# A change to a kernel

A Trainium2 kernel in raw Bass. Each change is traced through the code before it is run; then its result is given, and at the end why.

## The inputs

From the reference program:

~~~python
D_MODEL = 1024
BATCH = 1
SEQ = 256
DEPTH = 1
CHUNK = 64
GMLP_BLOCK = 128
GMLP_GROUPS = 4
GMLP_WIDTH = D_MODEL
GMLP_GROUP_DIM = GMLP_WIDTH // GMLP_GROUPS
SB_HEADS = 16
SB_HEAD_DIM = 64
SB_WIDTH = SB_HEADS * SB_HEAD_DIM
SB_QBLOCK = 128
D_FF = 2816
N_BRANCHES = 2
D_IN = 2 * GMLP_WIDTH + 3 * SB_WIDTH + N_BRANCHES * D_MODEL
EPS = 1e-6
DEPTH_2 = 2
N_HEADS = 16
HEAD_DIM = D_MODEL // N_HEADS
D_FF_2 = 4 * D_MODEL
N_A_LAYERS = DEPTH_2 // 2
N_B_LAYERS = DEPTH_2 - N_A_LAYERS
MOBA_BLOCK = 256
MOBA_TOPK = 3
MOBA_Q_CHUNK = 16
FOX_Q_BLOCK = 128
RMS_EPS = 1e-6
NEG_INF = -1e30
_drawn_inputs = setup_inputs
def setup_inputs(seed=0):
    out = dict(first_inputs(seed))
    for name, value in second_inputs(seed + 1).items():
        if name != "x":
            out[name + "_2"] = value
    return out
def setup_inputs(seed=0):
    import zlib
    import numpy as np
    out = dict(_drawn_inputs(seed))
    spreads = {}
    factors = {'b_gate': 5.164,
     'gmlp_ln_g': 4.17,
     'gmlp_ln_b': 3.738,
     'ff2_norm': 2.975,
     'attn_norm_2': 8.0,
     'kv_norm_2': 8.0,
     'mlp_norm_2': 3.553,
     'final_norm_2': 2.854}
    for name, (base, spread) in spreads.items():
        noise = np.random.default_rng([zlib.crc32(name.encode()), seed]).standard_normal(out[name].shape)
        drawn = base * np.exp(spread * noise) if base else spread * noise
        out[name] = __import__('jax').numpy.asarray(drawn.astype(out[name].dtype))
    for name, factor in factors.items():
        out[name] = (out[name] * factor).astype(out[name].dtype)
    return out
~~~

## The kernel

This version passes the check below. Parts that the changes do not touch are left out, as marked.

~~~python
from contextlib import ExitStack
import numpy as np
import concourse.bass as bass
from concourse import mybir
from concourse.alu_op_type import AluOpType as ALU
ACT = mybir.ActivationFunctionType
F32 = mybir.dt.float32
F32R = mybir.dt.float32r
BF16 = mybir.dt.bfloat16
I32 = mybir.dt.int32
AX_X = mybir.AxisListType.X
ds = bass.ds
P = 128
D = 1024
KT = D // P
TOK = 2
S = TOK * P
HEADS = 16
DH = 64
PAIRS = HEADS // 2
FF = 2816
FFC = 256
MLPC = 512
N_FF = FF // FFC
N_MLP = 4 * D // MLPC
GROUPS = 4
GD = D // GROUPS
CHUNK = 64
EPS = 1e-6
NEG = -1e30
FAR = 1e33
RING = 8
RAW = 4
WIDE = 1024
AHEAD = 4
PROJ_SEMS = lambda chunks: {"pj_done": 2 * chunks}
TR = lambda sets: {"tr_ready": 4, "tr_hi": 8 * sets, "tr_lo": 8 * sets}
STAT = {"ms_done": 2, "rms_done": 2, "rstd_done": 2}
def ff_sems(n):
    return {"up_done": 3 * n, "g_done": 4 * n, "nrm_done": 2 * n, "act_done": n, "h_done": n, "ht_hi": n, "ht_lo": n,
            "diag_done": 1, "rbc_ready": 1, "rbc_done": 1, "x_done": 4, "units": RING * n}
def mlp_sems(n):
    return {"up_done": 3 * n, "g_done": 4 * n, "h_done": 2 * n, "ht_hi": 2 * n, "ht_lo": 2 * n, "x_done": 4,
            "units": RING * n}
def att_sems(extra):
    return {"diag_done": 1, "rbc_ready": 1, "rbc_done": 1, "vall_done": 4, "v_done": PAIRS, "qt_done": PAIRS,
            "kt_done": PAIRS, "z_ready": HEADS, "r_ready": HEADS, "w_done": HEADS, "y_ready": PAIRS,
            "y_hi": PAIRS, "y_lo": PAIRS, "units": RING + 4 * PAIRS, **extra}
STICK = {"abs_done": HEADS, "exp_done": HEADS, "ln_done": HEADS, "sp_done": HEADS, "spm_done": HEADS,
         "wm_done": HEADS}
SOFT = {"sm_done": HEADS, "max_done": HEADS, "p_done": HEADS, "rs_done": HEADS, "pn_done": HEADS}
PHASES = [
    ("turn_ff1", TR(1)), ("stat_ff1", STAT), ("ff1", ff_sems(N_FF)),
# ... lines 54 to 57 left out
    ("turn_ff2", TR(1)), ("stat_ff2", STAT), ("ff2", ff_sems(N_FF)),
# ... lines 59 to 61 left out
    ("turn_mlp0", TR(1)), ("stat_mlp0", STAT), ("mlp0", mlp_sems(N_MLP)),
    ("turn_fox", TR(2)), ("stat_fox", STAT), ("fox", att_sems(SOFT)),
    ("w_o1", {"units": 8, "x_done": 4}),
    ("turn_mlp1", TR(1)), ("stat_mlp1", STAT), ("mlp1", mlp_sems(N_MLP)),
    ("final2", {**STAT, "x_done": 2}),
]
def begins():
    now, at = {}, {}
    for name, adds in PHASES:
        at[name] = dict(now)
        for key, n in adds.items():
            now[key] = now.get(key, 0) + n
    at["end"] = now
    return at
AT = begins()
UNITS = AT["end"]["units"]
def at(phase, key):
    return AT[phase].get(key, 0)
# ... lines 80 to 93 left out
UNIT = unit_shapes()
def landed_value(c, i):
    def upto(u):
        return sum(16 * UNIT[v][1] for v in range(u % RAW, u + 1, RAW))
    if isinstance(i, int) and i == 0:
        return upto(c)
    return upto(c) + (upto(c + RING) - upto(c)) * i
def two_blocks(nc, x_in, ff1_norm, ff1_w_gate, ff1_w_up, ff1_w_down, mix_norm, w_in, b_gate, gmlp_ln_g,
# ... lines 102 to 105 left out
    with ctx:
        def sb(name, shape, dt=F32, scope=ctx):
            return scope.enter_context(nc.sbuf_tensor(name, shape, dt))
        def sem(name):
            return ctx.enter_context(nc.semaphore(name))
# ... lines 111 to 115 left out
        xt = sb("xt", [P, KT, 2, S], F32R)
        xt_hi, xt_lo = xt[:, :, 0, :], xt[:, :, 1, :]
        yt_hi = sb("yt_hi", [P, KT, S], F32R)
        yt_lo = sb("yt_lo", [P, KT, S], F32R)
        ht_hi = sb("ht_hi", [P, 4, S], F32R)
        ht_lo = sb("ht_lo", [P, 4, S], F32R)
        work = [sb(f"work{n}", [P, 2, 512]) for n in range(3)]
        ws = side[:, 0, 0:GROUPS * P].rearrange("p (g s) -> p g s", g=GROUPS)
# ... lines 124 to 127 left out
        ident = sb("ident", [P, P])
# ... lines 129 to 132 left out
        gain_rows = sb("gain_rows", [P, P])
        gain = sb("gain", [P, 88])
        diag = work[1][:, :, 0:P]
        rbc = sb("rbc", [P, S])
# ... lines 137 to 173 left out
        bank = [ctx.enter_context(nc.psum_tensor(f"bank{n}", [P, 512], F32)) for n in range(8)]
        up_bank, t_bank = bank[4:8], bank[6:8]
        q_bank, k_bank, y_bank, rbc_bank = bank[0], bank[1], bank[3], bank[4]
# ... lines 177 to 190 left out
        def tiles(w):
            return w.rearrange("(k p) n -> p k n", p=P)
        win, wba, wbb, wout = (tiles(w[0]) for w in (w_in, w_branch_a, w_branch_b, w_out))
        qkv_moba = [tiles(moba_w_qkv_2[0])[:, :, n * D:(n + 1) * D] for n in range(3)]
        kv = tiles(w_kv_2)
        qkv_fox = [tiles(fox_w_q_2[0]), kv[:, :, 0:D], kv[:, :, D:2 * D]]
        qkv_stick = [win[:, :, (2 + n) * D:(3 + n) * D] for n in range(3)]
        wo = [tiles(w_o_2[n]) for n in range(2)]
        def turn_banks(phase):
            return bank[0:2] if phase in ("turn_ff1", "turn_ff2", "turn_mlp0", "turn_mlp1") else t_bank
        def flat(v):
            return v.rearrange("p a b -> p (a b)")
        def consumed(eng, c, i=0):
            eng.wait_ge(s["used"], RING + c + 1 + RING * i)
        block = ctx.enter_context(nc.Block())
        @block.sync
        def _(sp):
            def room(c, i):
                sp.wait_ge(s["lo_ready"], RING + c - RAW + 1 + RING * i)
            def send(c, i, dst, src):
                sp.dma_start(dst, src).then_inc(landed[c % RAW], 16)
            def slot(c, k, w):
                return raw[:, c % RAW, 0:w].rearrange("p (k n) -> p k n", k=k)
            def small_loads():
                rows = [mix_norm[0:1], ff2_norm[0:1], attn_norm_2[0:1], attn_norm_2[1:2],
                        mlp_norm_2[0:1], mlp_norm_2[1:2], kv_norm_2.rearrange("(a n) -> a n", a=1)]
                for n, g in enumerate(rows):
                    sp.dma_start(gain_rows[8 * n + 8:8 * n + 16, :], g.rearrange("a (k p) -> (a k) p", p=P))\
                        .then_inc(s["rows_in"], 16)
                sp.dma_start(gain_rows[64:68, :], gmlp_b_s[0]).then_inc(s["rows_in"], 16)
                sp.dma_start(gain_rows[68:76, :], final_norm.rearrange("(k p) -> k p", p=P))\
                    .then_inc(s["rows_in"], 16)
                sp.dma_start(ws, gmlp_w_s[0].rearrange("g t s -> t g s")).then_inc(s["ws_in"], 16)
            def ff_units(phase, w_gate, w_up, w_down, after_first=None):
                b = at(phase, "units")
                wg, wu, wd = tiles(w_gate[0]), tiles(w_up[0]), tiles(w_down[0])
                def gate_up(c, i, chunk):
                    for j in range(4):
                        room(c + j, i)
                        for half, w in enumerate((wg, wu)):
                            send(c + j, i, slot(c + j, 2, 1024)[:, :, half * FFC:(half + 1) * FFC],
                                 w[:, 2 * j:2 * j + 2, ds(chunk * FFC, FFC)])
                def down(c, i, chunk):
                    for j in range(4):
                        room(c + j, i)
                        send(c + j, i, slot(c + j, 1, 512),
                             wd[:, ds(2 * chunk + j % 2, 1), (j // 2) * 512:(j // 2) * 512 + 512])
# ... lines 238 to 244 left out
            def mlp_units(phase, w_up, w_down):
                b = at(phase, "units")
                wu, wd = tiles(w_up), tiles(w_down)
                def up(c, i, chunk):
                    for j in range(4):
                        room(c + j, i)
                        send(c + j, i, slot(c + j, 2, 1024), wu[:, 2 * j:2 * j + 2, ds(chunk * MLPC, MLPC)])
                def down(c, i, chunk):
                    for j in range(4):
                        room(c + j, i)
                        send(c + j, i, slot(c + j, 2, 1024),
                             wd[:, ds(4 * chunk + 2 * (j % 2), 2), (j // 2) * 512:(j // 2) * 512 + 512])
# ... lines 257 to 263 left out
                def pair(c, i, pr):
                    for n, w in enumerate((q_w, k_w)):
                        for j in range(2):
                            u = c + 2 * n + j
                            room(u, i)
                            send(u, i, slot(u, 4, 512), w[:, 4 * j:4 * j + 4, ds(pr * P, P)])
# ... lines 270 to 278 left out
                def body(i, first):
                    for e in range(2):
                        for j in range(4):
                            c = b + 4 * e + j
                            room(c, i)
                            if n > 1 and e == 0 and j == 0:
                                sp.sem_inc(s["sp_turns"], 1)
                            send(c, i, slot(c, 2, 1024), w[:, 2 * j:2 * j + 2, ds(first + 512 * e, 512)])
# ... lines 287 to 312 left out
            def const(ins, name="const_done"):
                ins.then_inc(s[name], 1)
                count["n"] += 1
                pool.wait_ge(s[name], count["n"])
# ... lines 317 to 335 left out
            def causal(buf, h):
                v = buf[:, h, 0:512].rearrange("p (b t) -> p b t", b=2)[:, :, 0:P]
                return pool.affine_select(out=v, in_=v, compare_op=ALU.is_gt, fill=0.0, base=0,
                                          pattern=[[0, 2], [1, P]], channel_multiplier=-1)
# ... lines 340 to 358 left out
            def pairs(phase):
                for e in range(2):
                    pair(phase, e, e, False)
                for i in range(1, PAIRS // 2):
                    for e in range(2):
                        pair(phase, 2 * i + e, e, True)
            def normalized(phase, n):
                pool.wait_ge(s["rbc_done"], at(phase, "rbc_done") + 1)
                by_token = rbc[:].unsqueeze(1).broadcast_to([P, 2, S])
                for m in range(n):
                    for part in range(2):
                        pool.wait_ge(s["g_done"], at(phase, "g_done") + 4 * m + 2 * part + 2)
                        pool.tensor_tensor(work[1][:, part, :].rearrange("p (a b) -> p a b", a=2),
                                           work[0][:, part, :].rearrange("p (a b) -> p a b", a=2), by_token,
                                           ALU.mult).then_inc(s["nrm_done"], 1)
# ... lines 374 to 409 left out
        def _(act):
# ... lines 411 to 414 left out
            def hi(c, i=0):
                if c >= UNITS:
                    return
                w = UNIT[c][0]
                act.wait_ge(landed[c % RAW], landed_value(c, i))
                act.wait_ge(s["used"], c + 1 + RING * i)
                act.activation(w_hi[:, c % RING, 0:w], raw[:, c % RAW, 0:w], ACT.Copy).then_inc(s["hi_ready"], 1)
            def stat(phase, ready=None):
                act.preload_act_table_set("sqrt_and_others")
                for tok in range(TOK):
                    if ready is None:
                        act.wait_ge(s["x_done"], at(phase, "x_done"))
                    elif tok == 0:
                        ready()
                    act.activation(work[2][:].rearrange("p a b -> p (a b)"), x[:, tok, :], ACT.Square,
                                   scale=1.0 / 32.0, accum_out=ms[:, tok:tok + 1]).then_inc(s["ms_done"], 1)
                    act.wait_ge(s["ms_done"], at(phase, "ms_done") + tok + 1)
                    act.activation(rms[:, tok:tok + 1], ms[:, tok:tok + 1], ACT.Sqrt, bias=eps[:])\
                        .then_inc(s["rms_done"], 1)
            def turned(phase, half, sets):
                banks = turn_banks(phase)
                for b in range(2):
                    act.wait_ge(s["tr_ready"], at(phase, "tr_ready") + 2 * half + b + 1)
                    for k in range(4 * half + 2 * b, 4 * half + 2 * b + 2):
                        for dst, g in sets:
                            src = banks[b][:, (k % 2) * S:(k % 2 + 1) * S]
                            scale = 1.0 if g is None else gain[:, 8 * g + k:8 * g + k + 1]
                            act.activation(dst[:, k, :], src, ACT.Copy, scale=scale).then_inc(s["tr_hi"], 1)
            def ffn(phase, n, stats):
                b, gated = at(phase, "units"), phase in ("ff1", "ff2")
                parts = 1 if gated else 2
                def chunk(c, m, before=lambda: None):
                    hi(c + 4)
                    hi(c + 5)
                    before()
                    hi(c + 6)
                    hi(c + 7)
                    if gated:
                        if m == 0:
                            act.wait_ge(s["rbc_ready"], at(phase, "rbc_ready") + 1)
                            act.activation(rbc[:], bank[0][:, 0:S], ACT.Copy).then_inc(s["rbc_done"], 1)
                        act.wait_ge(s["nrm_done"], at(phase, "nrm_done") + 2 * m + 1)
                        act.activation(work[2][:, 0, :], work[1][:, 0, :], ACT.Silu).then_inc(s["act_done"], 1)
                    hi(c + 8)
                    hi(c + 9)
                    if m:
                        consumed(act, c + 3)
                    for t in range(parts):
                        act.wait_ge(s["h_done"], at(phase, "h_done") + parts * m + t + 1)
                        src = work[2][:, 1, :] if gated else work[1][:, t, :]
                        act.activation(flat(ht_hi[:, 2 * t:2 * t + 2, :]), src, ACT.Copy).then_inc(s["ht_hi"], 1)
                    hi(c + 10)
                    hi(c + 11)
                chunk(b, 0, stats)
                for m in range(1, n):
                    chunk(b + RING * m, m)
            def attention(phase, soft, turn_b, stats):
# ... lines 472 to 474 left out
                def values(e):
                    consumed(act, b + 4 * e + 3)
                    for tok in range(TOK):
                        act.activation(side[:, tok, e * 512:(e + 1) * 512], bank[2 * e + tok][:], ACT.Copy,
                                       scale=rstd[:, tok:tok + 1]).then_inc(s["vall_done"], 1)
# ... lines 480 to 500 left out
                def second_part(pr, e):
                    for h in range(2):
                        act.wait_ge(s["r_ready"], hp + 2 * pr + h + 1)
                        src = t_bank[h] if soft else bank[4 + 2 * e + h]
                        act.activation(work[2][:, h, 0:3 * P], src[:, 0:3 * P], ACT.Copy if soft else ACT.Exp)\
                            .then_inc(s["w_done"], 1)
                def y_part(pr):
                    act.wait_ge(s["y_ready"], at(phase, "y_ready") + pr + 1)
                    act.activation(yt_hi[:, ds(pr, 1), :], y_bank[:, 0:S], ACT.Copy).then_inc(s["y_hi"], 1)
                def cycle(c, i, pr, e):
                    hi(c, i)
                    hi(c + 1, i)
                    second_part(pr, e)
                    hi(c + 2, i)
                    first_part(pr + 1, 1 - e)
                    hi(c + 3, i)
                    y_part(pr)
# ... lines 518 to 531 left out
                act.wait_ge(s["rbc_ready"], at(phase, "rbc_ready") + 1)
                act.activation(rbc[:], rbc_bank[:, 0:S], ACT.Copy).then_inc(s["rbc_done"], 1)
                hi(b + 12)
                hi(b + 13)
# ... lines 536 to 553 left out
                def body(i):
                    for e in range(2):
                        for j in range(4):
                            hi(b + 4 * e + AHEAD + j, i)
                        if evac:
                            evac(2 * i + e, e, b + 4 * e + 3, i)
# ... lines 560 to 570 left out
            def gelu(m, e, c, i):
                for tok in range(TOK):
                    consumed(act, c, i)
                    act.activation(a_uv[:, tok, ds(m * 512, 512)], bank[2 * e + tok][:], ACT.Gelu,
                                   scale=rstd[:, tok:tok + 1])\
                        .then_inc(s["pj_done"], 1)
            def sigmoid(m, e, c, i):
                for tok in range(TOK):
                    act.wait_ge(s["pj_done"], at("gates", "pj_done") + 2 * m + tok + 1)
                    g = gates[:, tok, ds(m * 512, 512)]
                    act.activation(g, g, ACT.Sigmoid).then_inc(s["gate_done"], 1)
            def w_o(phase, sets, next_turn):
                b = at(phase, "units")
                for u in range(AHEAD, AHEAD + 6):
                    hi(b + u)
                turned(next_turn, 0, sets)
                hi(b + 10)
                hi(b + 11)
# ... lines 589 to 623 left out
            def two_stats():
                stat("stat_final1")
                stat("stat_moba")
# ... lines 627 to 639 left out
            for half in range(2):
                for tok in range(TOK):
                    act.wait_ge(s["x_done"], at("mlp1", "x_done") + 2 * half + tok + 1)
                    dst = (ms_half if half == 0 else ms)[:, tok:tok + 1]
                    act.activation(work[2][:, tok, :], x[:, tok, half * 512:(half + 1) * 512], ACT.Square,
# ... lines 645 to 656 left out
        def _(dve):
            def lo(c, i=0):
                if c >= UNITS:
                    return
                w = UNIT[c][0]
                dve.wait_ge(s["hi_ready"], c + 1 + RING * i)
                dve.tensor_tensor(w_lo[:, c % RING, 0:w], raw[:, c % RAW, 0:w],
                                  w_hi[:, c % RING, 0:w].bitcast(F32), ALU.subtract).then_inc(s["lo_ready"], 1)
            def root(phase, dst=rstd):
                for tok in range(TOK):
                    dve.wait_ge(s["rms_done"], at(phase, "rms_done") + tok + 1)
                    dve.reciprocal(dst[:, tok:tok + 1], rms[:, tok:tok + 1]).then_inc(s["rstd_done"], 1)
            def final(phase):
                for tok in range(TOK):
                    dve.wait_ge(s["rms_done"], at(phase, "rms_done") + tok + 1)
                    dve.reciprocal(rstd_f[:, tok:tok + 1], rms[:, tok:tok + 1]).then_inc(s["rstd_done"], 1)
                    dve.wait_ge(s["rstd_done"], at(phase, "rstd_done") + tok + 1)
                    dve.scalar_tensor_tensor(x[:, tok, :], x[:, tok, :], rstd_f[:, tok:tok + 1], row_gain[:],
                                             ALU.mult, ALU.mult).then_inc(s["x_done"], 1)
            def turned(phase, half, sets):
                banks = turn_banks(phase)
# ... lines 678 to 689 left out
            def ffn(phase, n, stats):
                b, gated = at(phase, "units"), phase in ("ff1", "ff2")
                def chunk(c, m, before=lambda: None):
                    lo(c + 4)
                    lo(c + 5)
                    before()
                    lo(c + 6)
                    for q in range(4):
                        if q < 3:
                            dve.wait_ge(s["up_done"], at(phase, "up_done") + 3 * m + q + 1)
                        else:
                            consumed(dve, b + 3 if m == 0 else c - 1)
                        dve.tensor_reduce(work[0][:, q // 2, (q % 2) * S:(q % 2 + 1) * S],
                                          up_bank[q][:].rearrange("p (a b) -> p b a", a=2), AX_X, ALU.add)\
                            .then_inc(s["g_done"], 1)
                    lo(c + 7)
                    if gated:
                        dve.wait_ge(s["act_done"], at(phase, "act_done") + m + 1)
                        dve.wait_ge(s["nrm_done"], at(phase, "nrm_done") + 2 * m + 2)
                        dve.tensor_tensor(work[2][:, 1, :], work[2][:, 0, :], work[1][:, 1, :], ALU.mult)\
                            .then_inc(s["h_done"], 1)
                    else:
                        for t in range(2):
                            dve.wait_ge(s["g_done"], at(phase, "g_done") + 4 * m + 2 * t + 2)
                            dve.scalar_tensor_tensor(work[1][:, t, :], work[0][:, t, :], 0.0, work[0][:, t, :],
                                                     ALU.max, ALU.mult).then_inc(s["h_done"], 1)
                    lo(c + 8)
                    lo(c + 9)
                    for t in range(1 if gated else 2):
                        dve.wait_ge(s["ht_hi"], at(phase, "ht_hi") + (m if gated else 2 * m + t) + 1)
                        dve.tensor_tensor(flat(ht_lo[:, 2 * t:2 * t + 2, :]),
                                          work[2][:, 1, :] if gated else work[1][:, t, :],
                                          flat(ht_hi[:, 2 * t:2 * t + 2, :]).bitcast(F32), ALU.subtract)\
                            .then_inc(s["ht_lo"], 1)
                    lo(c + 10)
                    lo(c + 11)
                chunk(b, 0, stats)
                for m in range(1, n):
                    chunk(b + RING * m, m)
            def diagonal(phase):
                dve.wait_ge(s["rstd_done"], at(phase, "rstd_done"))
                for tok in range(TOK):
                    ins = dve.tensor_scalar(diag[:, tok, :], ident[:], rstd[:, tok:tok + 1], None, ALU.mult)
                ins.then_inc(s["diag_done"], 1)
            def squared_root(phase):
                root(phase)
                dve.wait_ge(s["rstd_done"], at(phase, "rstd_done") + 2)
                dve.tensor_tensor(rstd_sq[:], rstd[:], rstd[:], ALU.mult).then_inc(s["rsq_done"], 1)
            def add_half(phase, scale, half, last_unit):
                consumed(dve, last_unit)
                for tok in range(TOK):
                    v = x[:, tok, half * 512:(half + 1) * 512]
                    by = rstd_sq[:, tok:tok + 1] if scale is None else scale
                    dve.scalar_tensor_tensor(v, bank[2 * half + tok][:], by, v, ALU.mult, ALU.add)\
                        .then_inc(s["x_done"], 1)
            def ffn_end(phase, scale, between):
                b = at(phase, "units") + dict(PHASES)[phase]["units"]
                add_half(phase, scale, 0, b - 3)
                between()
                add_half(phase, scale, 1, b - 1)
            def attention(phase, kind, turn_b, stats):
# ... lines 751 to 753 left out
                def q_evac(c, i, e):
                    consumed(dve, c + 1, i)
                    dve.scalar_tensor_tensor(qt[:, e, :], q_bank[:, 0:S], float(DH) ** -0.5, rbc[:],
                                             ALU.mult, ALU.mult).then_inc(s["qt_done"], 1)
                def k_evac(c, i, e):
                    consumed(dve, c + 3, i)
                    dve.tensor_tensor(kt[:, e, :], k_bank[:, 0:S], rbc[:], ALU.mult).then_inc(s["kt_done"], 1)
                def first_part(pr):
                    if kind == "stick":
                        return
                    for h in range(2):
                        dve.wait_ge(s["z_ready"], hp + 2 * pr + h + 1)
                        a, z = work[0][:, h, 0:3 * P], bank[4 + h][:, 0:3 * P]
                        if kind == "moba":
                            dve.scalar_tensor_tensor(a, dist[:], nslope[:, ds(2 * pr + h, 1)], z,
                                                     ALU.mult, ALU.add).then_inc(s["sm_done"], 1)
                        else:
                            dve.scalar_tensor_tensor(a[:, 0:P], z[:, 0:P], cn[:, 0, ds(2 * pr + h, 1)],
# ... lines 772 to 795 left out
                def y_part(pr):
                    dve.wait_ge(s["y_hi"], at(phase, "y_hi") + pr + 1)
                    dve.tensor_tensor(yt_lo[:, ds(pr, 1), :], y_bank[:, 0:S],
                                      yt_hi[:, ds(pr, 1), :].bitcast(F32), ALU.subtract).then_inc(s["y_lo"], 1)
                def cycle(c, i, pr, e, project=True):
                    for u in range(3):
                        lo(c + u, i)
                    first_part(pr + 1)
                    lo(c + 3, i)
                    second_part(pr + 1, 1 - e)
                    y_part(pr)
                    if project:
                        q_evac(c, i, e)
                        k_evac(c, i, e)
# ... lines 810 to 847 left out
            def chunks(phase, evac=None):
                b, n = at(phase, "units"), dict(PHASES)[phase]["units"] // RING
                def body(b, i, m0):
                    for e in range(2):
                        for j in range(4):
                            lo(b + 4 * e + AHEAD + j, i)
                        if evac:
                            evac(m0 + e, e, b + 4 * e + 3, i)
                if n > 1:
                    for i in range(0, n - 1):
                        body(b, i, 2 * i)
                body(b + RING * (n - 1), 0, 2 * (n - 1))
            def gate_bias(m, e, c, i):
                for tok in range(TOK):
                    consumed(dve, c, i)
                    g = gates[:, tok, ds(m * 512, 512)]
                    dve.scalar_tensor_tensor(g, bank[2 * e + tok][:], rstd[:, tok:tok + 1], g,
                                             ALU.mult, ALU.add).then_inc(s["pj_done"], 1)
            def gated(phase, half):
                def evac(m, e, c, i):
                    for tok in range(TOK):
                        consumed(dve, c, i)
                        g = gates[:, tok, half * D + m * 512:half * D + (m + 1) * 512]
                        v = side[:, tok, m * 512:(m + 1) * 512]
                        if half:
                            dve.tensor_tensor(v, bank[2 * e + tok][:], g, ALU.mult).then_inc(s["pj_done"], 1)
                        else:
                            t = work[1][:, tok, :]
                            dve.tensor_tensor(t, bank[2 * e + tok][:], g, ALU.mult).then_inc(s["pj_done"], 1)
                            dve.wait_ge(s["pj_done"], at(phase, "pj_done") + 2 * m + tok + 1)
                            dve.tensor_tensor(v, v, t, ALU.add).then_inc(s["m_done"], 1)
                return evac
            def w_o(phase, between):
                b = at(phase, "units")
                for u in range(4, 8):
                    lo(b + u)
                add_half(phase, 1.0, 0, b + 3)
                for u in (8, 9):
                    lo(b + u)
                between()
                for u in (10, 11):
                    lo(b + u)
                add_half(phase, 1.0, 1, b + 7)
            dve.sem_inc(s["lo_ready"], RING)
            dve.wait_ge(s["gain_ready"], 1)
            dve.tensor_copy(gain[:, 0:8], bank[2][:, 0:8]).then_inc(s["gain_cols"], 1)
            dve.wait_ge(s["gain_cols"], 1)
            turned("turn_ff1", 0, [(xt_lo, xt_hi, 0)])
            lo(0)
            turned("turn_ff1", 1, [(xt_lo, xt_hi, 0)])
            for u in range(1, AHEAD):
                lo(u)
            def first_stats():
                root("stat_ff1")
                diagonal("ff1")
                dve.wait_ge(s["gain_ready"], 2)
                dve.tensor_copy(gain[:, 8:76], bank[2][:, 8:76]).then_inc(s["gain_cols"], 1)
                dve.wait_ge(s["ws_ready"], 1)
                w3 = bank[3][:].rearrange("p (g t) -> p g t", g=GROUPS)
                dve.memset(wst[CHUNK:P, :, 0:CHUNK], 0.0)
                dve.tensor_copy(wst[0:CHUNK, :, :], w3[0:CHUNK, :, :])
                dve.tensor_copy(wst[CHUNK:P, :, CHUNK:P], w3[CHUNK:P, :, CHUNK:P]).then_inc(s["wst_done"], 1)
                dve.wait_ge(s["gain_cols"], 2)
                dve.tensor_tensor(gain[:, 80:88], gain[:, 68:76], gain[:, 24:32], ALU.mult).then_inc(s["gain_prod"], 1)
            ffn("ff1", N_FF, first_stats)
            ffn_end("ff1", 0.5, lambda: turned("turn_mix", 0, [(xt_lo, xt_hi, 1)]))
# ... lines 914 to 933 left out
            for n in range(TOK * GROUPS):
# ... lines 935 to 938 left out
                dve.scalar_tensor_tensor(u, bank[4 + 2 * tok + g // 2][:, (g % 2) * GD:(g % 2 + 1) * GD],
                                         gain[:, 64 + g:65 + g], u, ALU.add, ALU.mult).then_inc(s["ya_done"], 1)
            dve.wait_ge(s["gate_done"], 8)
            b = at("branch_b", "units")
# ... lines 943 to 976 left out
            def ff2_stats():
                root("stat_ff2")
                diagonal("ff2")
            ffn("ff2", N_FF, ff2_stats)
            ffn_end("ff2", 0.5, lambda: turned("turn_moba", 0, [(xt_lo, xt_hi, 10)]))
            def two_roots():
                dve.wait_ge(s["gain_in2"], 16)
                final("stat_final1")
                root("stat_moba")
                dve.wait_ge(s["rstd_done"], at("moba", "rstd_done"))
                dve.tensor_tensor(rstd[:], rstd[:], rstd_f[:], ALU.mult).then_inc(s["rprod_done"], 1)
            dve.wait_ge(s["const2_done"], 8 + HEADS)
            attention("moba", "moba", lambda: turned("turn_moba", 1, [(xt_lo, xt_hi, 10)]), two_roots)
# ... lines 990 to 995 left out
            dve.wait_ge(s["wf_hi_done"], 1)
            dve.tensor_tensor(wf_lo[:], wf[:], wf_hi[:].bitcast(F32), ALU.subtract).then_inc(s["wf_lo_done"], 1)
            attention("fox", "fox", lambda: turned("turn_fox", 1, fox_sets), lambda: root("stat_fox"))
            w_o("w_o1", lambda: turned("turn_mlp1", 0, [(xt_lo, xt_hi, 6)]))
# ... lines 1000 to 1006 left out
        def _(pe):
            def ready(c, i=0):
                pe.wait_ge(s["lo_ready"], RING + c + 1 + RING * i)
            def three(dst, a, b, first, last):
                for n, (p, q) in enumerate(((a[1], b[0]), (a[0], b[0]), (a[0], b[1]))):
                    ins = pe.matmul(dst, p, q, start=first and n == 0, stop=last and n == 2)
                return ins
            def slot(c, k, w):
                return [buf[:, c % RING, 0:w].rearrange("p (k n) -> p k n", k=k) for buf in (w_hi, w_lo)]
            def part(pairs, k, cols):
                return [buf[:, k, cols] for buf in pairs]
            def tok_cols(tok):
                return slice(tok * P, (tok + 1) * P)
            def turn(phase, src, half, sets=1, wait=None):
                if half:
                    pe.wait_ge(s["tr_lo"], at(phase, "tr_lo") + 4 * sets)
                wait(half)
                banks = turn_banks(phase)
                for b in range(2):
                    for k in range(4 * half + 2 * b, 4 * half + 2 * b + 2):
                        for tok in range(TOK):
                            o = (k % 2) * S + tok * P
                            ins = pe.transpose(banks[b][:, o:o + P], src[:, tok, k * P:(k + 1) * P], ident[:])
                    ins.then_inc(s["tr_ready"], 1)
            def turn_x(phase, half, before, sets=1):
                turn(phase, x, half, sets,
                     lambda half: pe.wait_ge(s["x_done"], at(before, "x_done") + 2 * half + 2))
            def rows_times(c, i, banks, src, js=range(4), first_wait=None, hooks={}):
                for j in js:
                    if j in hooks:
                        hooks[j]()
                    ready(c + j, i)
                    if first_wait:
                        first_wait(j)
                    w = slot(c + j, 2, 1024)
                    for k in (2 * j, 2 * j + 1):
                        for tok in range(TOK):
                            ins = three(banks[tok][:], part(src, k, tok_cols(tok)), [v[:, k % 2, :] for v in w],
                                        k == 0, k == KT - 1)
                    ins.then_inc(s["used"], 1)
            def stationary(phase, sets=1):
                return lambda j: pe.wait_ge(s["tr_lo"], at(phase, "tr_lo") + sets * (2 * j + 2))
            def token_rows(phase):
                pe.wait_ge(s["diag_done"], at(phase, "diag_done") + 1)
                dst = bank[0] if phase in ("ff1", "ff2") else rbc_bank
                for tok in range(TOK):
                    ins = pe.matmul(dst[:, tok * P:(tok + 1) * P], ones[:], diag[:, tok, :], start=True, stop=True)
                ins.then_inc(s["rbc_ready"], 1)
            def ffn(phase, turn_phase, n, start, end, third=lambda: None, opening=lambda: None):
                b, gated = at(phase, "units"), phase in ("ff1", "ff2")
                tiles_in = 2 if gated else 4
                parts = 1 if gated else 2
                def up(c, m, first_wait=None, hooks={}):
                    for j in range(4):
                        if j in hooks:
                            hooks[j]()
                        ready(c + j)
                        if first_wait:
                            first_wait(j)
                        w_h, w_l = slot(c + j, 2, 1024)
                        for q in range(4):
                            if j == 0 and m:
                                pe.wait_ge(s["g_done"], at(phase, "g_done") + 4 * (m - 1) + q + 1)
                            cols = slice(q * P, (q + 1) * P)
                            for k in (2 * j, 2 * j + 1):
                                pe.matmul(up_bank[q][:, 0:S], w_l[:, k % 2, cols], xt_hi[:, k, :],
                                          start=k == 0, stop=False, skip_group_check=True)
                                ins = pe.matmul(up_bank[q][:], w_h[:, k % 2, cols], flat(xt[:, k, :, :]),
                                                start=False, stop=k == KT - 1, skip_group_check=True)
                            if j == 3 and q < 3:
                                ins.then_inc(s["up_done"], 1)
                        ins.then_inc(s["used"], 1)
                def down(c, m, last):
                    for j in range(4):
                        if last and j == 3:
                            end()
                        ready(c + j)
                        if j == 0:
                            pe.wait_ge(s["ht_lo"], at(phase, "ht_lo") + parts * (m + 1))
                        half, n_k = j // 2, tiles_in // 2
                        w = slot(c + j, n_k, n_k * 512)
                        for k in range(n_k):
                            row = (j % 2) * n_k + k
                            for tok in range(TOK):
                                ins = three(bank[2 * half + tok][:], part((ht_hi, ht_lo), row, tok_cols(tok)),
                                            [v[:, k, :] for v in w], m == 0 and row == 0,
                                            last and row == tiles_in - 1)
                        ins.then_inc(s["used"], 1)
                up(b, 0, stationary(turn_phase), {1: start, 2: third})
                if gated:
                    token_rows(phase)
                for m in range(n - 1):
                    up(b + RING * m + 4, m + 1)
                    if m == 0:
                        if gated:
                            pe.wait_ge(s["rbc_done"], at(phase, "rbc_done") + 1)
                        opening()
                    down(b + RING * m + 8, m, False)
                down(b + RING * n - 4, n - 1, True)
            def attention(phase, kind, turn_phase, turn_b, fill):
                b = at(phase, "units")
                hp = at(phase, "z_ready")
                sets = 2 if kind == "fox" else 1
                xq = (xq_hi, xq_lo) if kind == "fox" else (xt_hi, xt_lo)
                xkv = (xt_hi, xt_lo)
                def z_bank(e, h):
                    return bank[4 + 2 * e + h] if kind == "stick" else bank[4 + h]
                def project(c, i, n):
                    ready(c + n, i)
                    dst, src = ((q_bank, xq), (k_bank, xkv))[n // 2]
                    w = slot(c + n, 4, 512)
                    for k in range(4 * (n % 2), 4 * (n % 2) + 4):
                        ins = three(dst[:, 0:S], [v[:, k % 4, :] for v in w], part(src, k, slice(0, S)),
                                    k == 0, k == KT - 1)
                    ins.then_inc(s["used"], 1)
# ... lines 1122 to 1181 left out
                def cycle(c, i, pr, e):
                    middle(pr, e)
                    scores(pr + 1, 1 - e)
                    project(c, i, 0)
                    weighted(pr, e)
                    for n in (1, 2, 3):
                        project(c, i, n)
                rows_times(b, 0, bank[0:2], xkv, first_wait=stationary(turn_phase, sets), hooks={1: turn_b})
                rows_times(b + 4, 0, bank[2:4], xkv)
                if kind == "fox":
# ... lines 1192 to 1237 left out
                pe.wait_ge(s["y_lo"], at(phase, "y_lo") + PAIRS - 1)
                weighted(PAIRS - 1, 1)
                fill(3)
            def chunk(phase, c, i, m, e, src, first_wait=None, hooks={}, bank_wait=False):
                if bank_wait:
                    pe.wait_ge(s["pj_done"], at(phase, "pj_done") + 2 * m - 2)
                rows_times(c, i, bank[2 * e:2 * e + 2], src, first_wait=first_wait, hooks=hooks)
            def fill_with(phase, src, first_wait=None):
                return lambda j: rows_times(at(phase, "units"), 0, bank[0:2], src, (j,), first_wait)
            def outputs(phase):
                return lambda j: pe.wait_ge(s["y_lo"], at(phase, "y_lo") + 2 * j + 2)
            XT, YT = (xt_hi, xt_lo), (yt_hi, yt_lo)
            pe.sem_inc(s["used"], RING)
            pe.wait_ge(s["zero_done"], 1)
            pe.wait_ge(s["const_done"], 6)
            pe.wait_ge(s["gain_in"], 16)
            pe.transpose(bank[2][:, 0:8], gain_rows[0:8, :], ident[0:8, 0:8]).then_inc(s["gain_ready"], 1)
            def x_loaded(half):
                pe.wait_ge(s["x_in"], 32)
            turn("turn_ff1", x, 0, 1, x_loaded)
            turn("turn_ff1", x, 1, 1, x_loaded)
            def small_turns():
                pe.wait_ge(s["gain_cols"], 1)
                pe.wait_ge(s["rows_in"], 16 * 9)
                pe.transpose(bank[2][:, 0:76], gain_rows[0:76, :], ident[0:76, 0:76]).then_inc(s["gain_ready"], 1)
                pe.wait_ge(s["ws_in"], 16)
                for g in range(GROUPS):
                    ins = pe.transpose(bank[3][:, g * P:(g + 1) * P], ws[:, g, :], ident[:])
                ins.then_inc(s["ws_ready"], 1)
            def small_taken():
                pe.wait_ge(s["gain_cols"], 2)
                pe.wait_ge(s["wst_done"], 1)
            ffn("ff1", "turn_ff1", N_FF, lambda: None, lambda: turn_x("turn_mix", 0, "ff1"),
                small_turns, small_taken)
# ... lines 1272 to 1290 left out
            def ya_written(half):
                pe.wait_ge(s["ya_done"], TOK * GROUPS)
            pe.wait_ge(s["pj_done"], at("branch_b", "pj_done"))
            b = at("branch_b", "units")
# ... lines 1295 to 1301 left out
            def turn_m(half):
                turn("turn_m", side, half, 1, lambda half: pe.wait_ge(s["m_done"], 2 * half + 2))
# ... lines 1304 to 1318 left out
_INS = ["x", "ff1_norm", "ff1_w_gate", "ff1_w_up", "ff1_w_down", "mix_norm", "w_in", "b_gate", "gmlp_ln_g",
# ... lines 1320 to 1322 left out
def kernel(**inputs):
    import concourse.bacc as _bacc
    from concourse.bass_utils import run_bass_kernel_spmd as _run
    nc = _bacc.Bacc("TRN2", target_bir_lowering=False, num_devices=1)
    arrays, args = {}, []
    for name in _INS:
        a = np.ascontiguousarray(inputs[name])
        arrays[f"in_{name}"] = a
        args.append(nc.dram_tensor(f"in_{name}", a.shape, mybir.dt.from_np(a.dtype), kind="ExternalInput").ap())
    args.append(nc.dram_tensor("out_x", (1, S, D), F32, kind="ExternalOutput").ap())
    two_blocks(nc, *args)
    return _run(nc, [arrays], core_ids=[0]).results[0]["out_x"]
~~~

## The check

Each version is built for the chip and then run in the instruction-level simulator with its race detector on. The run must end, and the outputs must be finite and agree with the reference within bounds. A version can fail by a data race, a semaphore race, a deadlock, NaN or inf, wrong values, a read of memory that it has not written, or a refusal by the build. The simulator fills memory that was never written with NaN and refuses most reads of bytes that still belong to an earlier tile.

## Change 1, to the kernel above

~~~diff
--- before.py
+++ after.py
@@ -197,7 +197,11 @@
         qkv_stick = [win[:, :, (2 + n) * D:(3 + n) * D] for n in range(3)]
         wo = [tiles(w_o_2[n]) for n in range(2)]
         def turn_banks(phase):
-            return bank[0:2] if phase in ("turn_ff1", "turn_ff2", "turn_mlp0", "turn_mlp1") else t_bank
+            return t_bank
+        def up_banks(m):
+            return bank[0:4] if m == 0 else up_bank
+        def h_buffers(m):
+            return (ht_hi, ht_lo) if m % 2 == 0 else (yt_hi, yt_lo)
         def flat(v):
             return v.rearrange("p a b -> p (a b)")
         def consumed(eng, c, i=0):
@@ -452,17 +456,18 @@
                     if gated:
                         if m == 0:
                             act.wait_ge(s["rbc_ready"], at(phase, "rbc_ready") + 1)
-                            act.activation(rbc[:], bank[0][:, 0:S], ACT.Copy).then_inc(s["rbc_done"], 1)
+                            act.activation(rbc[:], bank[7][:, 0:S], ACT.Copy).then_inc(s["rbc_done"], 1)
                         act.wait_ge(s["nrm_done"], at(phase, "nrm_done") + 2 * m + 1)
                         act.activation(work[2][:, 0, :], work[1][:, 0, :], ACT.Silu).then_inc(s["act_done"], 1)
                     hi(c + 8)
                     hi(c + 9)
-                    if m:
-                        consumed(act, c + 3)
+                    if m > 1:
+                        consumed(act, c + 3 - RING)
                     for t in range(parts):
                         act.wait_ge(s["h_done"], at(phase, "h_done") + parts * m + t + 1)
                         src = work[2][:, 1, :] if gated else work[1][:, t, :]
-                        act.activation(flat(ht_hi[:, 2 * t:2 * t + 2, :]), src, ACT.Copy).then_inc(s["ht_hi"], 1)
+                        act.activation(flat(h_buffers(m)[0][:, 2 * t:2 * t + 2, :]), src, ACT.Copy)\
+                            .then_inc(s["ht_hi"], 1)
                     hi(c + 10)
                     hi(c + 11)
                 chunk(b, 0, stats)
@@ -700,7 +705,7 @@
                         else:
                             consumed(dve, b + 3 if m == 0 else c - 1)
                         dve.tensor_reduce(work[0][:, q // 2, (q % 2) * S:(q % 2 + 1) * S],
-                                          up_bank[q][:].rearrange("p (a b) -> p b a", a=2), AX_X, ALU.add)\
+                                          up_banks(m)[q][:].rearrange("p (a b) -> p b a", a=2), AX_X, ALU.add)\
                             .then_inc(s["g_done"], 1)
                     lo(c + 7)
                     if gated:
@@ -717,9 +722,9 @@
                     lo(c + 9)
                     for t in range(1 if gated else 2):
                         dve.wait_ge(s["ht_hi"], at(phase, "ht_hi") + (m if gated else 2 * m + t) + 1)
-                        dve.tensor_tensor(flat(ht_lo[:, 2 * t:2 * t + 2, :]),
-                                          work[2][:, 1, :] if gated else work[1][:, t, :],
-                                          flat(ht_hi[:, 2 * t:2 * t + 2, :]).bitcast(F32), ALU.subtract)\
+                        high, low = (flat(v[:, 2 * t:2 * t + 2, :]) for v in h_buffers(m))
+                        dve.tensor_tensor(low, work[2][:, 1, :] if gated else work[1][:, t, :],
+                                          high.bitcast(F32), ALU.subtract)\
                             .then_inc(s["ht_lo"], 1)
                     lo(c + 10)
                     lo(c + 11)
@@ -737,10 +742,11 @@
                 dve.tensor_tensor(rstd_sq[:], rstd[:], rstd[:], ALU.mult).then_inc(s["rsq_done"], 1)
             def add_half(phase, scale, half, last_unit):
                 consumed(dve, last_unit)
+                first = 2 * half if phase in ("ff1", "ff2", "mlp0", "mlp1") else 4 * half
                 for tok in range(TOK):
                     v = x[:, tok, half * 512:(half + 1) * 512]
                     by = rstd_sq[:, tok:tok + 1] if scale is None else scale
-                    dve.scalar_tensor_tensor(v, bank[2 * half + tok][:], by, v, ALU.mult, ALU.add)\
+                    dve.scalar_tensor_tensor(v, bank[first + tok][:], by, v, ALU.mult, ALU.add)\
                         .then_inc(s["x_done"], 1)
             def ffn_end(phase, scale, between):
                 b = at(phase, "units") + dict(PHASES)[phase]["units"]
@@ -901,9 +907,9 @@
                 root("stat_ff1")
                 diagonal("ff1")
                 dve.wait_ge(s["gain_ready"], 2)
-                dve.tensor_copy(gain[:, 8:76], bank[2][:, 8:76]).then_inc(s["gain_cols"], 1)
+                dve.tensor_copy(gain[:, 8:76], bank[4][:, 8:76]).then_inc(s["gain_cols"], 1)
                 dve.wait_ge(s["ws_ready"], 1)
-                w3 = bank[3][:].rearrange("p (g t) -> p g t", g=GROUPS)
+                w3 = bank[5][:].rearrange("p (g t) -> p g t", g=GROUPS)
                 dve.memset(wst[CHUNK:P, :, 0:CHUNK], 0.0)
                 dve.tensor_copy(wst[0:CHUNK, :, :], w3[0:CHUNK, :, :])
                 dve.tensor_copy(wst[CHUNK:P, :, CHUNK:P], w3[CHUNK:P, :, CHUNK:P]).then_inc(s["wst_done"], 1)
@@ -1048,7 +1054,7 @@
                 return lambda j: pe.wait_ge(s["tr_lo"], at(phase, "tr_lo") + sets * (2 * j + 2))
             def token_rows(phase):
                 pe.wait_ge(s["diag_done"], at(phase, "diag_done") + 1)
-                dst = bank[0] if phase in ("ff1", "ff2") else rbc_bank
+                dst = bank[7] if phase in ("ff1", "ff2") else rbc_bank
                 for tok in range(TOK):
                     ins = pe.matmul(dst[:, tok * P:(tok + 1) * P], ones[:], diag[:, tok, :], start=True, stop=True)
                 ins.then_inc(s["rbc_ready"], 1)
@@ -1065,13 +1071,13 @@
                             first_wait(j)
                         w_h, w_l = slot(c + j, 2, 1024)
                         for q in range(4):
-                            if j == 0 and m:
+                            if j == 0 and m > 1:
                                 pe.wait_ge(s["g_done"], at(phase, "g_done") + 4 * (m - 1) + q + 1)
                             cols = slice(q * P, (q + 1) * P)
                             for k in (2 * j, 2 * j + 1):
-                                pe.matmul(up_bank[q][:, 0:S], w_l[:, k % 2, cols], xt_hi[:, k, :],
+                                pe.matmul(up_banks(m)[q][:, 0:S], w_l[:, k % 2, cols], xt_hi[:, k, :],
                                           start=k == 0, stop=False, skip_group_check=True)
-                                ins = pe.matmul(up_bank[q][:], w_h[:, k % 2, cols], flat(xt[:, k, :, :]),
+                                ins = pe.matmul(up_banks(m)[q][:], w_h[:, k % 2, cols], flat(xt[:, k, :, :]),
                                                 start=False, stop=k == KT - 1, skip_group_check=True)
                             if j == 3 and q < 3:
                                 ins.then_inc(s["up_done"], 1)
@@ -1088,7 +1094,7 @@
                         for k in range(n_k):
                             row = (j % 2) * n_k + k
                             for tok in range(TOK):
-                                ins = three(bank[2 * half + tok][:], part((ht_hi, ht_lo), row, tok_cols(tok)),
+                                ins = three(bank[2 * half + tok][:], part(h_buffers(m), row, tok_cols(tok)),
                                             [v[:, k, :] for v in w], m == 0 and row == 0,
                                             last and row == tiles_in - 1)
                         ins.then_inc(s["used"], 1)
@@ -1096,11 +1102,13 @@
                 if gated:
                     token_rows(phase)
                 for m in range(n - 1):
-                    up(b + RING * m + 4, m + 1)
                     if m == 0:
                         if gated:
                             pe.wait_ge(s["rbc_done"], at(phase, "rbc_done") + 1)
                         opening()
+                    up(b + RING * m + 4, m + 1)
+                    if m == 0:
+                        pe.wait_ge(s["g_done"], at(phase, "g_done") + 4)
                     down(b + RING * m + 8, m, False)
                 down(b + RING * n - 4, n - 1, True)
             def attention(phase, kind, turn_phase, turn_b, fill):
@@ -1241,7 +1249,8 @@
             def chunk(phase, c, i, m, e, src, first_wait=None, hooks={}, bank_wait=False):
                 if bank_wait:
                     pe.wait_ge(s["pj_done"], at(phase, "pj_done") + 2 * m - 2)
-                rows_times(c, i, bank[2 * e:2 * e + 2], src, first_wait=first_wait, hooks=hooks)
+                first = 4 * e if phase in ("w_out", "w_o0", "w_o1") else 2 * e
+                rows_times(c, i, bank[first:first + 2], src, first_wait=first_wait, hooks=hooks)
             def fill_with(phase, src, first_wait=None):
                 return lambda j: rows_times(at(phase, "units"), 0, bank[0:2], src, (j,), first_wait)
             def outputs(phase):
@@ -1259,10 +1268,10 @@
             def small_turns():
                 pe.wait_ge(s["gain_cols"], 1)
                 pe.wait_ge(s["rows_in"], 16 * 9)
-                pe.transpose(bank[2][:, 0:76], gain_rows[0:76, :], ident[0:76, 0:76]).then_inc(s["gain_ready"], 1)
+                pe.transpose(bank[4][:, 0:76], gain_rows[0:76, :], ident[0:76, 0:76]).then_inc(s["gain_ready"], 1)
                 pe.wait_ge(s["ws_in"], 16)
                 for g in range(GROUPS):
-                    ins = pe.transpose(bank[3][:, g * P:(g + 1) * P], ws[:, g, :], ident[:])
+                    ins = pe.transpose(bank[5][:, g * P:(g + 1) * P], ws[:, g, :], ident[:])
                 ins.then_inc(s["ws_ready"], 1)
             def small_taken():
                 pe.wait_ge(s["gain_cols"], 2)
~~~

### Trace

1. The hunks in order.
 - `turn_banks` returns `t_bank` (banks 6, 7) for every phase. New `up_banks(m)` gives banks 0-3 at m = 0 and 4-7 after. New `h_buffers(m)` gives ht on even m and yt on odd m.
 - ACT ffn: rbc is read from bank 7; the `consumed` wait becomes `c + 3 - RING` for m > 1; the high part goes to `h_buffers(m)[0]`.
 - DVE ffn: the reduce reads `up_banks(m)`; the low part goes to `h_buffers(m)[1]`.
 - `add_half`: in ff/mlp phases the banks stay 2*half; in other phases they become 4*half.
 - first_stats reads bank 4 and bank 5. `token_rows` writes bank 7.
 - PE `up`: the g_done wait applies for m > 1 only, on `up_banks(m)`. `down` reads `h_buffers(m)`. The rbc wait and `opening` move before up(1), and g_done + 4 is waited before down(0).
 - `chunk`: banks 4*e in the w_out, w_o0 and w_o1 phases. `small_turns` writes banks 4 and 5.

2. Shapes. yt_hi and yt_lo are [P, KT, S] F32R. The slice `[:, 2t:2t+2, :]` flattens to 512 columns, as in ht. Gated phases use rows 0-1 and mlp phases rows 0-3, all below 8. `part(h_buffers(m), row, cols)` indexes the same way, so these operands are legal for ACT, DVE and PE.

3. h buffer reuse. At m = 2, c = b + 16, ACT waits `consumed(b + 11)`. Chunk 0's down units are b + 8 to b + 11, the last readers of ht. At m = 3 it waits b + 19, and down(1) is b + 16 to b + 19. At the last ff trip, m = 10, c = b + 80: the wait is b + 75, and down(8) is b + 72 to b + 75. DVE writes the low part after ht_hi of the same m, which follows ACT's wait. At m = 0 and 1 the earlier readers of ht are the previous ffn phase's downs, and those of yt are w_o's matmuls. The x_done + 4 wait of the turn that precedes the phase comes after every down or w_out unit. For an odd-m yt read by ff1 or ff2 and then rewritten by attention, y_hi needs later PE work; PE matmuls complete in program order by the Trainium skill's TensorE page.

4. Does yt hold data that must survive an ffn? Its printed users are attention's y_part and w_o's `YT`. Attention is followed by its output projection, before any ffn. ff1 precedes every attention. The users of the omitted phases between ff1 and ff2 write after ff1. No live value is seen.

5. up(0) on banks 0-3, entry to ff1. `turn` now writes banks 6, 7. PE first writes bank[2][:, 0:8] with the gain transpose. DVE copies it with gain_cols 1, and then `turned` needs gain_cols. up(0) writes bank 2 after `stationary`, which waits tr_lo >= 2. DVE's turned("turn_ff1") comes after its gain_cols wait, so bank 2 has been read. Bank 6, 7 turn reads are finished at tr_lo 8 (j = 3 waits tr_lo + 8), and `token_rows` writes bank 7 after that.

6. small_turns runs at hook 2 in up(0), writing banks 4 and 5. Banks 4, 5 are free then, since up(0) uses 0-3. DVE reads them in first_stats, which is `before()` after lo(5). `opening` (small_taken) waits gain_cols 2 and wst_done 1 and now precedes up(1), which writes bank 4. The moved line closes that.
 Deadlock question: does gain_cols 2 need anything PE has yet to do? first_stats needs rms, gain_ready 2 and ws_ready 1, all issued during up(0). It follows lo(4), lo(5), which need raw slots landed and `used` for the hi slots. hi(c + 5) waits used >= c + 6, which the seed of 8 gives. `diagonal` then precedes token_rows. No cycle.

7. rbc wait before up(1). PE waits rbc_done, which ACT issues after hi(c + 4) to hi(c + 7). hi(b + 7) needs used >= b + 8, already met by the seed, and raw data landed; SP's room(b + 7) needs lo_ready for unit b + 3, done. hi(c + 7) also precedes the rbc copy in ACT. hi itself needs no lo_ready of its own. The raw slot for b + 7 needs lo(b + 3), earlier. rbc_ready needs token_rows, which needs diag_done; DVE `before()` does it. ACT then reads bank 7 and PE writes up(1) bank 7 after rbc_done. No cycle is found.

8. up(1) without a g_done wait, on banks 4-7. Their earlier users are turn (6, 7: tr_lo full), rbc (rbc_done), small_turns (opening), and any earlier phase on 4, 5. For mlp0, mlp1 and ff2 the preceding projection now uses banks 0, 1 (e = 0) and 4, 5 (e = 1). DVE add_half half 1 reads 4, 5 and gives x_done 3, 4. turn_x half 1 waits x_done + 4 before its turn, via `start` at hook 1 for j = 1. So up(1) follows that.
 up(0) starts on banks 0-3 at j = 0 before that hook. Banks 0, 1 were read by half 0, whose x_done 2 is waited by turn half 0. Banks 2, 3 are not used by the projection now. That explains the 4*e move. Half 1 is on banks 4, 5 and is not touched in up(0) j = 0.

9. Turn half 0 of the next phase during the projection uses banks 6, 7, while the second half of w_o runs on 4, 5. Disjoint. At ffn's `end`, turn_x writes banks 6, 7 at j = 3 of the last down. Before the change, t_bank served turn_mix and turn_moba there too. The up(n-1) reduce reads of banks 6, 7 are closed by ht_lo of that m, waited at j = 0 of the last down and issued by DVE after the reduces. For turn_mlp1 after fox, banks 6, 7 were last read by ACT's second_part as w; y_done waits come after. For turn_mlp0, after moba, the same holds.

10. Chunks with both w_o halves. Does the first write to banks 4, 5 in w_o1 follow attention's readers? z banks 4, 5 are read by DVE first_part; the last pair's scores are consumed before its weights, and YT j = 3 waits y_lo. The e = 1 half comes after all four e = 0 units of the chunk. `fill(j)` uses `rows_times` on bank[0:2], which agrees with first = 0 for e = 0. For w_out, side is turned through m_done on `turn_m`; banks 4, 5 were read by ya's `scalar_tensor_tensor` much earlier and projections use 2*e. fill's first half and chunk's e = 1 agree with add_half's 4*half, if the hidden lines pass those phase names; the direct callers in the left-out lines cannot be confirmed. Printed w_o calls `add_half(phase, ...)` with "w_o1".

11. down(0) writes banks 0-3 with start. The readers are the m = 0 reduces: g_done + 4 is waited. The wait on ht_lo for m = 0 also implies it. up(2) waits `g_done + 4 + q + 1`: that is chunk 1's reduces on banks 4-7. Correct, and up(3) waits 8 + q + 1.

12. Group state: down(0) opens with start at row 0. In `down`, row 0 occurs at j = 0 and j = 2, so each of banks 0-3 gets first_mm once; `three` clears only on n == 0. up banks at m = 1 start with k == 0, w_l first: the first matmul on [0:S] clears the bank's bits, the second on 512 columns adds to 0:256 and overwrites 256:512. Unchanged.

13. DVE's up_done counts and the q = 3 wait. At m = 0 it is `consumed(b + 3)`. At m = 1 it is `consumed(c - 1)` = b + 7, where up(1) is units b + 4 to b + 7. Unchanged. The DVE reduce on bank q while PE still writes bank q + 1 is a different bank. With up(0): q = 0..2 up_done follows each bank's last matmul.
 New overlap: DVE reads banks 0-3 (m = 0) while PE goes on to token_rows on bank 7 and up(1) on 4-7. Disjoint banks. ACT reads bank 7 before up(1). DVE's small copies from 4, 5 overlap up(0) on 0-3 and token_rows on 7. small_turns writes 4 then 5: gain_ready 2 after bank 4; the DVE copy of bank 4 overlaps a write of bank 5 only.

14. Does up(1)'s early start disturb xt? up reads only xt; the next turned writes follow `end`. work buffers: nrm_done writes work[1] by Pool at m = 1 after g_done m = 1, DVE order unchanged. Pool's work[1] write at m = 1 part 0 against ACT's Silu read at m = 0: g_done 4 + 2 comes after DVE's m = 0 h_done and ht_lo, which follow act_done. In mlp, DVE overwrites work[1] at m = 1 while ACT's high copy read it at m = 0: ht_hi was waited. diag is work[1]; its PE read is before rbc_ready, and Pool waits rbc_done.

15. work[0] overwritten by DVE at m = 1 against Pool's reads at m = 0: h_done of m = 0 needed nrm_done + 2. Work[2][:, 0] overwritten by ACT's Silu at m = 1 against DVE's read at m = 0: nrm_done + 3 follows g_done 6, after that read. Work[2][:, 1] written by DVE at m = 1 against ACT's read: ht_hi waited at m = 0. None depended on the removed ACT wait.

16. Removed PE waits and later phases. After ff1, mix projections use banks 0, 1 then 2, 3, where down's results sit until add_half. These lines' waits are as before: turn_x half 0, half 1 with x_done, unaltered since ff add_half still uses 2*half. After w_out, w_o0 and w_o1 come only ffn phases, as step 8. Attention's stat and rbc_bank (bank 4) against turn_moba/turn_fox on 6, 7 are unchanged. After w_o1, mlp1's `final2` is unaffected.

17. Unit pacing: does ACT's weaker wait or PE's order stall? At m = 1, ACT's hi(c + 6) = unit b + 14 needs used of b + 6, which up(1) supplies. At m = 0, hi(b + 8) to hi(b + 11) need used of b to b + 3, up(0). hi(b + 10), hi(b + 11) follow the ht write. PE's up(1) needs lo(b + 4) to lo(b + 7); lo(c + 7) sits after the reduces, which need up(0) only. down(0) needs lo(b + 8) to lo(b + 11), which need `used` from up(0). up(2) at c = b + 12 needs units b + 12 to b + 15, which ACT issues in its chunk 1 before its h wait; hi(b + 15) needs used b + 7. All met.

18. Weighing. No printed line yields an unordered pair, a cycle or a wrong bank. The riskiest new access is up(0) writing banks 0-3 at a phase's start while add_half's second half is still being read; moving that half to banks 4, 5, with turn_x waiting x_done + 4 before up(1), closes it. The second is up(1) over banks 4, 5 and 7, closed by `opening` and the rbc_done wait. What remains open is the left-out callers of `chunk` and `add_half`. The forecast is a pass.

Verdict before the run: it passes the check (chance of passing: 83 in 100).

### Result

The version passed the check. It also gave the right result on a Trainium2 chip.

## Why change 1 passed

A near version failed with a data race:

~~~text
PsumBankConflict: PSUM bank conflict (core 0): DVE READ(bank2) and the earlier PE WRITE(bank2) both use PSUM bank 2, partitions 0-31, and nothing orders them: the earlier instruction is PE instruction #2334 and engine DVE is only synchronized with PE instructions through #2322.
Prior Instruction I-8882 :  PE Matmult out=[dt.float32@bank2_set:[[512, 128], [1, 512]]] in=[dt.float32r@xt_set+512:[[4096, 128], [1, 512]], dt.float32r@w_hi_set+768:[[8192, 128], [1, 128]]] start_tensor_calc=False stop_tensor_calc=False tile_size=(128, 128) tile_position=(0, 0) 
[cut]
~~~

From that version to this one:

~~~diff
--- before.py
+++ after.py
@@ -743,8 +743,9 @@
             def add_half(phase, scale, half, last_unit):
                 consumed(dve, last_unit)
+                first = 2 * half if phase in ("ff1", "ff2", "mlp0", "mlp1") else 4 * half
                 for tok in range(TOK):
                     v = x[:, tok, half * 512:(half + 1) * 512]
                     by = rstd_sq[:, tok:tok + 1] if scale is None else scale
-                    dve.scalar_tensor_tensor(v, bank[2 * half + tok][:], by, v, ALU.mult, ALU.add)\
+                    dve.scalar_tensor_tensor(v, bank[first + tok][:], by, v, ALU.mult, ALU.add)\
                         .then_inc(s["x_done"], 1)
             def ffn_end(phase, scale, between):
@@ -1249,5 +1250,6 @@
                 if bank_wait:
                     pe.wait_ge(s["pj_done"], at(phase, "pj_done") + 2 * m - 2)
-                rows_times(c, i, bank[2 * e:2 * e + 2], src, first_wait=first_wait, hooks=hooks)
+                first = 4 * e if phase in ("w_out", "w_o0", "w_o1") else 2 * e
+                rows_times(c, i, bank[first:first + 2], src, first_wait=first_wait, hooks=hooks)
             def fill_with(phase, src, first_wait=None):
                 return lambda j: rows_times(at(phase, "units"), 0, bank[0:2], src, (j,), first_wait)
~~~

`up(b, 0, ...)` now writes `up_banks(0)`, banks 0-3, as soon as `stationary` sees the first turned tiles. That needs only the first half of the turn, hence x_done + 2. The x_done + 4 wait sits in hook 1, after unit 0. An output projection whose second half lay in banks 2, 3 would still be being read there by `add_half(..., 1, ...)`.

`first = 4 * e if phase in ("w_out", "w_o0", "w_o1") else 2 * e` and its DVE counterpart move that half to banks 4, 5. up(0) leaves those alone, and up(1) comes after hook 1.

The near version kept `bank[2 * half + tok]`. Its message names a matmul from xt+512 (k = 1) and w_hi+768 (k = 1, q = 2), so unit 0 of an up into bank 2. Before and including it come 12 matmuls (three q, four each). 2334 - 12 = 2322, exactly the point DVE had waited for, which fits the projection's end (`consumed(dve, last_unit)`). The reader is `add_half` with half 1, the DVE read of bank 2 that the repair moves; the message does not name the phase.

The rule, from the message and the PSUM page, is that two engines on one bank and quadrant need an order. Before this change up(0) used banks 4-7, which protected the shared banks 2, 3.

The trace in hindsight. The forecast was right. Step 8 decided it: banks 2, 3 are no longer the projection's, while half 1 on banks 4, 5 is ordered by x_done + 4 before up(1). The near run confirms that hazard.
False: step 9, "y_done waits come after". The printed code names no such semaphore; attention has y_ready, y_hi and y_lo.
The counts in steps 3, 11 and 17 recount correctly, such as b + 75 at m = 10.
Steps 4, 10 and 16 rested partly on left-out lines: other users of yt, the callers of `chunk` and `add_half`, and the order of the hidden phases. The pass settles the doubt about the callers' phase names in step 10.

To carry over. When an accumulation's first chunk moves to other PSUM banks, check which engine still evacuates those banks from the previous phase, and whether the wait for that comes before the first matmul or only at a later hook.
